# A change to a kernel

A Trainium2 kernel in raw Bass for eight cores. Each change is traced through the code before it is run; then its result is given, and at the end why.

## The inputs

From the reference program:

~~~python
D_MODEL = 1024
BATCH = 4
SEQ = 4096
DEPTH = 1
CONV_DIM = D_MODEL
CONV_GROUPS = 8
CONV_K = 3
MLSTM_HEADS = 4
MLSTM_DQK = 128
MLSTM_DV = 256
MLSTM_DIM = MLSTM_HEADS * MLSTM_DV
CHUNK = 128
D_FF = 2816
N_MOD = 6
EPS = 1e-6
IN_SIZES = (CONV_DIM, CONV_DIM, CONV_DIM,
            MLSTM_HEADS * MLSTM_DQK, MLSTM_HEADS * MLSTM_DQK,
            MLSTM_DIM, MLSTM_DIM, MLSTM_HEADS, MLSTM_HEADS,
            D_MODEL, D_MODEL)
N_IN = 3 * CONV_DIM + 2 * MLSTM_HEADS * MLSTM_DQK + 2 * MLSTM_DIM + 2 * MLSTM_HEADS + 2 * D_MODEL
F_GATE_OFFSET = 3 * CONV_DIM + 2 * MLSTM_HEADS * MLSTM_DQK + 2 * MLSTM_DIM + MLSTM_HEADS
kernel_name = "hybrid_conv_mlstm_adaln_block"
def setup_inputs(seed: int = 0) -> dict:
    key = jax.random.key(seed)
    ks = jax.random.split(key, 20)
    f32 = jnp.float32
    nrm = lambda k, shape, scale: jax.random.normal(k, shape, f32) * scale
    b_in = nrm(ks[6], (DEPTH, N_IN), 0.01)
    f_bias = jnp.linspace(3.0, 6.0, MLSTM_HEADS, dtype=f32)
    b_in = b_in.at[:, F_GATE_OFFSET:F_GATE_OFFSET + MLSTM_HEADS].add(f_bias)
    return {
        "x": nrm(ks[0], (BATCH, SEQ, D_MODEL), 1.0),
        "c": nrm(ks[1], (BATCH, D_MODEL), 1.0),
        "w_ada": nrm(ks[2], (DEPTH, D_MODEL, N_MOD * D_MODEL), 0.5 * D_MODEL ** -0.5),
        "b_ada": nrm(ks[3], (DEPTH, N_MOD * D_MODEL), 0.01),
        "g_norm_mix": 1.0 + nrm(ks[4], (DEPTH, D_MODEL), 0.05),
        "w_in": nrm(ks[5], (DEPTH, D_MODEL, N_IN), D_MODEL ** -0.5),
        "b_in": b_in,
        "conv_mix_w": nrm(ks[7], (DEPTH, CONV_K, CONV_DIM), CONV_K ** -0.5),
        "mlstm_head_g": 1.0 + nrm(ks[8], (DEPTH, MLSTM_HEADS, MLSTM_DV), 0.05),
        "w_proj_conv": nrm(ks[9], (DEPTH, CONV_DIM, D_MODEL), CONV_DIM ** -0.5),
        "w_proj_mlstm": nrm(ks[10], (DEPTH, MLSTM_DIM, D_MODEL), MLSTM_DIM ** -0.5),
        "w_out": nrm(ks[11], (DEPTH, D_MODEL, D_MODEL), D_MODEL ** -0.5),
        "g_norm_ffn": 1.0 + nrm(ks[12], (DEPTH, D_MODEL), 0.05),
        "w_up": nrm(ks[13], (DEPTH, D_MODEL, 2 * D_FF), D_MODEL ** -0.5),
        "conv_ffn_w": nrm(ks[14], (DEPTH, CONV_K, D_FF), CONV_K ** -0.5),
        "w_down": nrm(ks[15], (DEPTH, D_FF, D_MODEL), D_FF ** -0.5),
        "g_final": 1.0 + nrm(ks[16], (D_MODEL,), 0.05),
    }
~~~

## The kernel

This version passes the check below. Parts that the changes do not touch are left out, as marked.

~~~python
import numpy as np
import concourse.bass as bass
import concourse.mybir as mybir
from concourse.bass_utils import run_bass_kernel_spmd
from contextlib import ExitStack
F32 = mybir.dt.float32
BF16 = mybir.dt.bfloat16
AF = mybir.ActivationFunctionType
ALU = mybir.AluOpType
AX = mybir.AxisListType
D = 1024
DFF = 2816
# ... lines 13 to 17 left out
NPF = 16
# ... lines 19 to 29 left out
          [(C0 + i * 128, 128, 3072 + i * 128) for i in range(8)]]
TBS = [[(C0 - HAL, 512), (C0 - HAL + 512, 258), (C0 - HAL + 770, 258)], [(C0, 512), (C0 + 512, 512)]]
GROUPS = {"f": [[[0, 1, 2], [3, 4, 5], [6, 7, 8]], [[0, 1, 2, 3], [4, 5, 6, 7]]],
          "h2": [[[0, 1], [2, 3], [4, 5], [6, 7], [8]], [[0, 1], [2, 3], [4, 5], [6, 7]]]}
NCH = [9, 8]
T0S = [C0 - HAL, C0]
NT = C0 + 1024
XSEQ = [(c * 128, PLAST if c == NPF - 1 else 128) for c in range(NPF)] + [(2048 - HAL, HAL)] + [(2048 + i * 128, 128) for i in range(8)]
PGROUPS = [[0, 1], [2, 3, 4, 5], [6, 7, 8, 9], [10, 11, 12, 13], [14, 15]]
PGROUP_OF = {c: g for g, cs in enumerate(PGROUPS) for c in cs}
XF = [6, 7, 8, 0, 1, 2, 3, 4, 5]
def group_of(kind, st, c):
    return next(g for g, cs in enumerate(GROUPS[kind][st]) if c in cs)
def chunks_in(st, t0, n):
    return [c for c, (a, p, _) in enumerate(CHUNKS[st]) if a < t0 + n and t0 < a + p]
def groups_in(kind, st, t0, n):
    return sorted({group_of(kind, st, c) for c in chunks_in(st, t0, n)})
# ... lines 47 to 53 left out
def mix_orders(st):
    nb, nch = len(TBS[st]), NCH[st]
    fill, at, t = [], {}, 0.0
# ... lines 57 to 63 left out
    for c in range(nch):
        unit("v", c)
        if c == 0:
            fill.append((t, ("G5", st)))
# ... lines 68 to 73 left out
    for j in range(8):
        if st == 0 and j in ADA_AT:
            fill.append((t, ("ada", ADA_AT[j])))
# ... lines 77 to 86 left out
    for c in range(nch):
        m = max(first + c * period, at["v", c, 1] + 3.0)
        late = max(m + 15.0, gates_done + 3.0 + 2.0 * c)
        mem += [(m, ("S", c)), (m + 1.0, ("K", c)), (m + 4.0, ("X", c, 0)), (m + 4.01, ("X", c, 1)), (m + 7.0, ("P", c, 0)), (m + 8.0, ("P", c, 1)),
                (late, ("D", c, 0)), (late + 1.0, ("D", c, 1))]
    pe = [x for _, x in sorted(fill + mem, key=lambda e: e[0])]
    us = {"S": 0.3, "K": 0.3, "X": 0.45, "P": 0.25, "D": 0.25, "v": 1.71, "G5": 0.1, "ada": 2.0}
# ... lines 94 to 97 left out
    act = [(when[x], ("ev",) + x) for x in pe if x[0] in ("o", "x", "gc", "X", "G5")]
    dve = [(when[x], ("ev",) + x) for x in pe if x[0] in ("v", "S", "K", "P", "D", "c", "b", "G5", "ada")]
# ... lines 100 to 109 left out
    order = lambda v: [x for _, x in sorted(v, key=lambda e: e[0])]
    return pe, order(act), order(dve)
MIX = [mix_orders(0), mix_orders(1)]
FSEQ_PE = [("G1", 2), ("G2", 2), ("G3", 2), ("G5", 2), ("M", 0), ("M", 1), ("k", 0, 0), ("k", 1, 0), ("gs", 0), ("k", 2, 0), ("k", 3, 0),
           ("k", 0, 1), ("k", 1, 1), ("k", 2, 1), ("k", 3, 1)]
# ... lines 115 to 121 stand in the diff
        [("G0", 1), ("q", 0), ("G1", 1), ("q", 1), ("G2", 1), ("q", 2), ("G3", 1), ("q", 3), ("G4", 1), ("k", 0), ("k", 1), ("k", 2), ("k", 3)]]
NGC = {0: 9, 1: 8, 2: NPF}
PASSES = [[(0, None), (1, 0), (2, 1), (3, 2), (4, 3)], [(5, 4), (6, 5), (7, 6), (0, 7)]]
OUT_PE = [[("out", 0), ("out", 1), ("out", 2), ("out", 3), ("tr", 0), ("out", 4), ("out", 5), ("tr", 1), ("out", 6), ("out", 7), ("tr", 2), ("out", 8)],
          [("out", 0), ("out", 1), ("out", 2), ("out", 3), ("tr", 0), ("out", 4), ("out", 5), ("tr", 1), ("out", 6), ("out", 7), ("tr", 2)]]
OUT_ACT = [[("sq", 0), ("sq", 1), ("sq", 2), ("sq", 3), ("tr", 0), ("sq", 4), ("sq", 5), ("tr", 1), ("sq", 6), ("sq", 7), ("tr", 2), ("sq", 8)],
           [("sq", 0), ("sq", 1), ("sq", 2), ("sq", 3), ("tr", 0), ("sq", 4), ("sq", 5), ("tr", 1), ("sq", 6), ("sq", 7), ("tr", 2)]]
OUT_DVE = [[("out", 0), ("xn", 0), ("out", 1), ("out", 2), ("xn", 1), ("out", 3), ("xn", 2), ("tr", 0), ("out", 4), ("xn", 3), ("out", 5), ("xn", 4),
            ("tr", 1), ("out", 6), ("xn", 5), ("out", 7), ("xn", 6), ("tr", 2), ("out", 8), ("xn", 7), ("xn", 8)],
           [("out", 0), ("out", 1), ("xn", 0), ("out", 2), ("xn", 1), ("out", 3), ("xn", 2), ("tr", 0), ("out", 4), ("xn", 3), ("out", 5), ("xn", 4),
            ("tr", 1), ("out", 6), ("xn", 5), ("out", 7), ("xn", 6), ("tr", 2), ("xn", 7)]]
# ... lines 133 to 137 left out
def weight_tiles():
    out = {}
    for n in (2, 3):
        out["ada", n] = ("w_ada", n * TW, 8, 512)
    out["k", 0] = ("w_in", IN_K, 8, 512)
    for n in (0, 1):
        out["ada", n] = ("w_ada", n * TW, 8, 512)
    for st in range(2):
# ... lines 146 to 152 left out
        for h in range(2):
            for nm, o in (("x", IN_X), ("c", IN_C), ("b", IN_B)):
                out[nm, st, h] = ("w_in", o + h * TW, 8, 512)
            if st == 0:
                for n in (4 + 2 * h, 5 + 2 * h):
                    out["ada", n] = ("w_ada", n * TW, 8, 512)
# ... lines 159 to 188 left out
    def up(self, fam, *key, n=1):
        self.total[fam] = self.total.get(fam, 0) + n
        self.value[(fam,) + key] = self.total[fam]
        return self.sem(fam), n
    def at(self, fam, *key):
        return self.sem(fam), (1 if self.known is None else self.known[(fam,) + key])
# ... lines 195 to 200 left out
class Banks:
    def __init__(self, known):
        self.known, self.at, self.held, self.n, self.kept = known, {}, {}, 0, set()
    def _own(self, b, name, freed):
        before = self.held.get(b)
# ... lines 206 to 212 left out
        self.at[name] = b
# ... lines 214 to 219 left out
        self.at[name] = b
# ... lines 221 to 223 left out
        self.at[name] = b
        return b, self._own(b, name, freed)
    def of(self, name):
        return 0 if self.known is None else self.known[name]
class Slots:
# ... lines 229 to 235 left out
    def free(self, key, *behind):
        self.order.append((key, behind))
# ... lines 238 to 243 left out
def build(known):
    nc = bass.Bass("TRN2", target_bir_lowering=False)
    K = Ctx()
    K.nc = nc
    dram = lambda name, shape, kind="ExternalInput": nc.dram_tensor(name, list(shape), F32, kind=kind).ap()
    K.dr = {n: dram(n, s) for n, s in (
        ("xin", [4096, D]), ("pcol", [128, NPC]), ("bada_row", [1, 2048]), ("b_row", [1, 1536]), ("g_final", [1, D]),
        ("w_gate", [128, 64]), ("w_ada", [128, 12 * TW]), ("w_in", [128, 16 * TW]), ("w_proj_conv", [128, 2 * TW]),
        ("w_proj_mlstm", [128, 2 * TW]), ("w_out", [128, 2 * TW]), ("w_up_a", [128, 8 * DFF]), ("w_up_g", [128, 8 * DFF]),
        ("w_down", [128, 2 * 22 * 512]))}
    K.dr["y"] = dram("y", [2048, D], kind="ExternalOutput")
    with ExitStack() as es:
        K.T = Tally(nc, es, known and known["sem"])
        K.P = Banks(known and known["bank"])
        K.S = Slots(known and known["slot"])
# ... lines 259 to 264 left out
    return nc, {"sem": K.T.value, "bank": K.P.at, "slot": K.S.order}
# ... lines 266 to 269 left out
    K.identb = sb("identb", [128, 128], BF16)
    K.identf = sb("identf", [128, 128])
    K.maskf = sb("maskf", [128, 128])
    K.onesf = sb("onesf", [128, 128])
    K.onesb = sb("onesb", [128, 128], BF16)
    K.pcol = sb("pcol_t", [128, NPC])
    K.modc = sb("modc", [128, 48])
    K.G1 = sb("G1", [128, 8])
    K.G2 = sb("G2", [128, 8])
    K.bqs = sb("bqs", [128, 4])
    K.scol = sb("scol", [128, 8], BF16)
    K.scolbc = sb("scolbc", [128, 8, 128], BF16)
    K.wgate = sb("wgate", [128, 8, 8], BF16)
    K.gt1bc = sb("gt1bc", [128, D], BF16)
    K.gt2bc = sb("gt2bc", [128, D], BF16)
    K.gfinbc = sb("gfinbc", [128, D])
    K.bvbc = sb("bvbc", [128, D], BF16)
    K.C32 = sb("C32", [128, 4, 257])
    K.Cb = sb("Cb", [128, 4, 257], BF16)
    K.mcarry = sb("mcarry", [1, 4])
    K.uhalo = sb("uhalo", [128, 8, 2])
    K.ahalo = sb("ahalo", [128, NFF, 2])
    K.wslot = [sb(f"wslot{i}", [128, 8, 512], BF16) for i in range(NSLOT)]
    K.xt = [sb(f"xt{i}", [128, D])[:] for i in range(2)]
    K.xnb = [sb(f"xnb{i}", [128, D], BF16) for i in range(4)]
    K.sqj = sb("sqj", [128, D], BF16)
    K.stat = sb("stat", [128, 3 * 72])
    K.sml = [sb(f"sml{i}", [128, 12]) for i in range(2)]
    K.gmt = {n: sb("gm_" + n, [128, 64]) for n in ("abs", "e", "logf", "alpha", "b", "tmp", "wG", "sold", "dmin", "wGp", "wGpr")}
    K.gmr = {n: sb("gr_" + n, [1, 72]) for n in ("arow", "grow", "mb", "mp", "sold")}
    K.acol = sb("gm_acol", [128, 1])
    K.graw = sb("graw", [128, 16, 8])
    K.graws = sb("graws", [128, 9, 8])
    K.grow8 = sb("grow8", [128, 8])
    K.psum = es.enter_context(nc.psum_tensor("psum", [128, 8, 512], F32))
# ... lines 305 to 310 left out
    def at(region, o, shape, dt=F32):
        n = 1
        for s_ in shape[1:]:
            n *= s_
        b0 = off[region] + o
        if dt == BF16:
            v = flat[0:shape[0], b0 // 4:b0 // 4 + n // 2].bitcast(BF16)
        else:
            v = flat[0:shape[0], b0 // 4:b0 // 4 + n]
        if len(shape) == 3:
            v = v.rearrange("p (a b) -> p a b", b=shape[2])
        elif len(shape) == 4:
            v = v.rearrange("p (a b c) -> p a b c", b=shape[2], c=shape[3])
        return v
    K.hT = at("A", 0, [128, 8, NTP], BF16)
    K.sgoT = at("B", 0, [128, 8, NTP], BF16)
    K.qT = at("C", 0, [128, 4, NTP], BF16)
    K.kT = at("C", 8320, [128, 4, NTP], BF16)
    K.zT = at("C", 0, [128, 8, NTP], BF16)
    K.ktok = at("D", 0, [128, 9, 512], BF16)
    K.vaug = at("D", 9216, [128, 9, 4, 257], BF16)
    K.ycT = at("E", 0, [128, 8, NTP], BF16)
    K.x1 = at("D", 0, [128, 8, D])
    K.xt = K.xt + [at("C", i * 4096, [128, D]) for i in range(4)] + [at("A", i * 4096, [128, D]) for i in range(3)]
    K.xs = at("F", 0, [128, NTP])
    K.u = at("F", 4160, [128, NTP + 2])
    K.t3 = at("F", 8336, [128, NTP])
    K.sgf = [at("F", 0, [128, NTP]), at("F", 8336, [128, NTP])]
    K.Sm = [at("F", 12512 + i * 1024, [128, 4, 128], BF16) for i in range(2)]
    K.Xs = at("F", 14560, [128, 4, 257])
    K.sg = [at("F", i * 2080, [128, NTP], BF16) for i in range(2)]
    K.zc = [at("F", 4160 + i * 4160, [128, NTP]) for i in range(2)]
    K.badabc = at("F", 18688, [128, 512])
    K.act = ([at("B", j * 2080, [128, NTP], BF16) for j in range(8)] + [at("C", j * 2080, [128, NTP], BF16) for j in range(8)]
             + [at("F", j * 2080, [128, NTP], BF16) for j in range(6)])
    K.as_ = [at("F", 12480 + i * 4168, [128, NTP + 2]) for i in range(2)]
    K.t3f = [at("E", 16640 - 8320 + i * 4160, [128, NTP]) for i in range(2)]
    K.xnp = [at("D", i * 2048, [128, D], BF16) for i in range(13)] + [at("E", i * 2048, [128, D], BF16) for i in range(3)]
    K.kwp = at("B", 0, [128, 16, 512], BF16)
    K.hTp = [at("F", i * 8192, [128, 8, 512], BF16) for i in range(2)]
    K.MT = at("F", 0, [128, 8, 512], BF16)
    K.nsb = at("F", 16384, [128, 512])
    K.shn = [at("F", 18432 + i * 2048, [128, 512]) for i in range(2)]
    K.bkbc = at("E", 3 * 2048, [128, 512], BF16)
    K.shbc = at("E", 3 * 2048 + 1024, [128, 8, 128], BF16)
    K.rmsb = at("F", 16384, [128, NPF, 128], BF16)
    K.xnb = [t[:] for t in K.xnb] + [at("F", 8192 + i * 2048, [128, D], BF16) for i in range(4)] + [at("E", 9216, [128, D], BF16)]
# ... lines 358 to 361 left out
    K.wv = wv
    K.row = lambda n, c, w=1: K.gmr[n][0:1, c * 4:(c + w) * 4]
    names = ([("p", c) for c in range(NPF)] + [("f", st, i) for st in range(2) for i in range(NCH[st])]
             + [("h2", st, c) for st in range(2) for c in range(NCH[st])] + [("y", st, c) for st in range(2) for c in range(8)])
    K.stat_of = {n: i * 3 for i, n in enumerate(names)}
# ... lines 367 to 369 left out
    K.xnb_of, K.xnb_before, held = {}, {}, {}
    for name, i in seq:
        K.xnb_of[name] = i
        K.xnb_before[name] = held.get(i)
        held[i] = name
    K.xt_of, K.xt_before, held = {}, {}, {0: ("f", 0, 3), 1: ("f", 0, 4)}
    for n, name in enumerate([("r", 0, 0)] + [("f", 1, c) for c in range(8)]):
        K.xt_of[name] = n % 2
        K.xt_before[name] = held.get(n % 2)
# ... lines 379 to 384 left out
    kind, st, c = name
# ... lines 386 to 390 left out
def pe_program(K):
    pe, T, P, S, psum = K.nc.tensor, K.T, K.P, K.S, K.psum
# ... lines 393 to 402 left out
    def ada_cols(n):
        w = weights(("ada", n))
        b, olds = P.take(("ada", n), "dve_out")
        freed(olds)
        for cb in range(4):
            for k in range(8):
                ins = pe.matmul(psum[:, b, cb:cb + 1], lhsT=w[:, k, cb * 128:(cb + 1) * 128], rhs=K.scol[:, k:k + 1], start=(k == 0), stop=(k == 7))
        ins.then_inc(*T.up("psum", "ada", n))
    def ada_bcast(n):
# ... lines 412 to 416 left out
        ins.then_inc(*T.up("psum", "ada", n))
    def ada(n):
# ... lines 419 to 446 left out
    def unit_h(kind, name, st, key, col0, freed_by, blocks=None):
# ... lines 448 to 452 left out
    def prefix_keys(c):
# ... lines 454 to 464 left out
        ins.then_inc(*T.up("psum", "kp", c))
# ... lines 466 to 470 left out
        ins.then_inc(*T.up("psum", "gp", c))
    def shift_rows():
        pe.wait_ge(*T.at("shbc", 1))
        for k in range(8):
            ins = pe.matmul(psum[:, 7, NPF * 8:NPF * 8 + 8], lhsT=K.shbc[:, k, :], rhs=K.wgate[:, k, :], start=(k == 0), stop=(k == 7))
        ins.then_inc(*T.up("psum", "row8"))
        w = weights(("k", 0))
        b, olds = P.take(("row",), "dve_out")
        freed(olds)
        for k in range(8):
            ins = pe.matmul(psum[:, b, :], lhsT=K.shbc[:, k, :], rhs=w[:, k, :], start=(k == 0), stop=(k == 7))
        ins.then_inc(*T.up("psum", "row"))
# ... lines 483 to 492 left out
    def gate_step(kind, st):
# ... lines 494 to 512 left out
        elif kind == "G5":
# ... lines 514 to 516 left out
            pe.matmul(psum[:, b4, 0:ng], lhsT=K.onesf[0:1, :], rhs=K.row("mp", 0, NGC[st]), start=True, stop=True).then_inc(*T.up("psum", "g4", st))
            if st < 2:
# ... lines 519 to 521 left out
                pe.matmul(psum[:, b5, 0:ng], lhsT=K.onesf[0:1, :], rhs=K.row("sold", 0, NGC[st]), start=True, stop=True).then_inc(*T.up("psum", "g5", st))
# ... lines 523 to 528 left out
        P.kept = set(took.values())
# ... lines 530 to 545 left out
        P.kept = set()
# ... lines 547 to 590 left out
    def mem_A(st, c):
# ... lines 592 to 597 left out
        ins.then_inc(*T.up("psum", "S", st, c))
# ... lines 599 to 694 left out
        for kind, c in OUT_PE[st]:
# ... lines 696 to 712 left out
    def up(st):
        nb = len(TBS[st])
        for kind, j, part in UPSEQ[st]:
            if kind == "tr":
                h2_group(st, j)
                continue
            blocks = (range(1), range(1, nb), range(nb))[part]
            key = ("u" + kind, st, j // 4)
            unit_h("h2", key[:1] + (st, j), st, key, (j % 4) * 128, "act_out" if kind == "a" else "dve_out", blocks)
            if part > 0 and (j % 4 == 3 or j == NFF - 1):
                S.free(key, "psum", *key[:1], st, j, nb - 1)
    def down(st):
        main = [c for c in range(NCH[st]) if CHUNKS[st][c][1] == 128]
        for i in range(2):
# ... lines 727 to 739 left out
            for s in range(3):
                S.free(("dn", st, i, s), "psum", "dn", st, i, main[-1])
    pe.wait_ge(*T.at("scol", 0))
    for n in (2, 3):
        ada_cols(n)
        S.free(("ada", n), "psum", "ada", n)
    P.keep(7, ("gp",), "dve_out")
# ... lines 747 to 750 left out
    for g, cs in enumerate(PGROUPS):
        for c in cs:
            if 0 < g < len(PGROUPS) - 1 and c in cs[-2:]:
                prefix_group(g + 1, cs[-2:].index(c))
            prefix_keys(c)
# ... lines 756 to 765 stand in the diff
            front(0, i)
        elif kind == "gs":
            stage_gates(0)
        elif kind == "M":
            prefix_state(PASSES[i], FRONT_M if i == 1 else {})
        elif kind == "k":
# ... lines 772 to 774 left out
    S.free(("k", 0), "psum", "k", 0, 3, 2)
    for st in range(2):
        if st == 1:
            stage_gates(1)
        for kind, i in KSEQ[st]:
            if kind in "qk":
                unit_h("f", (kind, st, i), st, (kind, st), i * 128, "act_out")
                if i == 3:
                    S.free((kind, st), "psum", kind, st, 3, len(TBS[st]) - 1)
# ... lines 784 to 792 left out
def act_program(K):
    act, T, P, psum, pcol, modc = K.nc.scalar, K.T, K.P, K.psum, K.pcol, K.modc
# ... lines 795 to 809 left out
    def prefix_group(g):
        n = sum(XSEQ[c][1] for c in PGROUPS[g])
        if g >= 2:
            act.wait_ge(*T.at("psum", "gp", PGROUPS[g - 2][-1]))
        for k in (0, 3, 6):
            act.activation(out=K.hTp[g % 2][:, k, 0:n], in_=psum[:, P.of(("tr", "p", g, k)), 0:n], func=AF.Identity, scale=K.G1[:, k:k + 1])._wait_ge(
# ... lines 816 to 825 left out
    def evac(name, st, i, out, func, **kw):
        t0, n = TBS[st][i]
        act.activation(out=out[:, t0:t0 + n], in_=psum[:, P.of(name + (i,)), 0:n], func=func, **kw)._wait_ge(*T.at("psum", *name, i)).then_inc(*T.up("act_out", *name, i))
# ... lines 829 to 834 left out
    def gate_step(kind, st):
# ... lines 836 to 840 left out
        elif kind == "G1":
            act.activation(out=gr["grow"][:, 0:ng], in_=psum[0:1, P.of(("g1", st)), 0:ng], func=AF.Copy)._wait_ge(*T.at("psum", "g1", st)).then_inc(*T.up("act_out", "g1", st))
        elif kind == "G3":
            act.activation(out=gr["arow"][:, 0:ng], in_=psum[0:1, P.of(("g3", st)), 0:ng], func=AF.Copy)._wait_ge(*T.at("psum", "g3", st)).then_inc(*T.up("act_out", "g3", st))
        elif kind == "G4" and st < 2:
            act.activation(out=K.row("sold", 0, NGC[st]), in_=K.row("sold", 0, NGC[st]), func=AF.Exp)._wait_ge(*T.at("gate", "sold_in", st)).then_inc(*T.up("gate_act", "sold", st))
        elif kind == "G5":
# ... lines 848 to 850 left out
            act.activation(out=gm["sold"][:, 0:ng], in_=psum[:, P.of(("g5", st)), 0:ng], func=AF.Copy)._wait_ge(*T.at("psum", "g5", st)).then_inc(*T.up("act_out", "g5", st))
            act.activation(out=gm["wG"][:, 0:ng], in_=gm["tmp"][:, 0:ng], func=AF.Exp)._wait_ge(*T.at("gate", "tmp", st)).then_inc(*T.up("wG", st))
            act.activation(out=gm["dmin"][:, 0:ng], in_=gm["b"][:, 0:ng], func=AF.Exp, scale=-1.0)._wait_ge(*T.at("dve_out", "g4", st)).then_inc(*T.up("dmin", st))
    def prefix_state(accs):
        for _, fb in accs:
            if fb is None:
                act.activation(out=K.nsb, in_=psum[:, P.of(("Mn",)), :], func=AF.Copy)._wait_ge(*T.at("psum", "Mn")).then_inc(*T.up("act_out", "Mn"))
# ... lines 858 to 862 left out
    def need(*evs):
        for ev in evs:
            if T.new("act", ev):
                act.wait_ge(*ev)
# ... lines 867 to 965 left out
    def up(st):
        nb = len(TBS[st])
        for kind, j, part in UPSEQ[st]:
            if kind == "tr":
                h2_group(st, j)
            elif kind == "a":
                up_a(st, j, (range(1), range(1, nb), range(nb))[part])
# ... lines 973 to 989 left out
    for kind, i, *part in FSEQ_ACT:
# ... lines 991 to 993 left out
        elif kind == "f":
            if i == 0:
                act.wait_ge(*T.at("xn", "f", 0, 2))
# ... lines 997 to 999 left out
        elif kind == "k":
            if (i, part) == (0, [0]):
                act.wait_ge(*T.at("xn", "f", 0, 8))
# ... lines 1003 to 1020 left out
def dve_program(K):
# ... lines 1022 to 1029 left out
    def ada_cols(n):
        dve.tensor_tensor(out=modc[:, n * 4:n * 4 + 4], in0=psum[:, P.of(("ada", n)), 0:4], in1=pcol[:, PC_ADA + n * 4:PC_ADA + n * 4 + 4],
                          op=ALU.add)._wait_ge(*T.at("psum", "ada", n)).then_inc(*T.up("dve_out", "ada", n))
    def ada_bcast(n):
        dst, half = (K.gt1bc, n - 4) if n < 6 else (K.gt2bc, n - 10)
        dve.wait_ge(*T.at("bada", n))
        dve.tensor_tensor(out=dst[:, half * 512:(half + 1) * 512], in0=psum[:, P.of(("ada", n)), :], in1=K.badabc, op=ALU.add)._wait_ge(*T.at("psum", "ada", n)).then_inc(
            *T.up("dve_out", "ada", n))
    def need(*evs):
        for ev in evs:
            if T.new("dve", ev):
                dve.wait_ge(*ev)
    def ada(n):
        (ada_bcast if n in (4, 5, 10, 11) else ada_cols)(n)
    def gain(n, behind):
        dst, sc0, g0 = ((K.G1, 8, PC_GMIX), (K.G2, 32, PC_GFFN))[n - 1]
        dve.scalar_tensor_tensor(out=dst[:], in0=modc[:, sc0:sc0 + 8], scalar=1.0, in1=pcol[:, g0:g0 + 8], op0=ALU.add, op1=ALU.mult)._wait_ge(*T.at("dve_out", "ada", behind)).then_inc(
            *T.up("gain", n))
    def rstd(name, p):
        s = K.stat_of[name]
        dve.reciprocal(out=K.stat[0:p, s + 2:s + 3], in_=K.stat[0:p, s + 1:s + 2])._wait_ge(*T.at("sd", *name)).then_inc(*T.up("rs", *name))
        dve.wait_ge(*T.at("rs", *name))
        return K.stat[0:p, s + 2:s + 3]
    def norm(name, src, dst, p, behind=None):
        rs = rstd(name, p)
        if behind is not None:
            dve.wait_ge(*behind)
        dve.tensor_scalar(out=dst, in0=src, scalar1=rs, scalar2=None, op0=ALU.mult).then_inc(*T.up("xn", *name))
# ... lines 1058 to 1060 left out
    def transp(tag, dst, col0, n, G, sh0):
        two = tag[0] == "h2"
        for k in range(8):
# ... lines 1064 to 1066 left out
            b, c = P.of(("tr",) + tag + (last,)), 256 if two and k % 2 else 0
            dve.tensor_scalar(out=dst[:, k, col0:col0 + n], in0=psum[:, b, c:c + n], scalar1=G[:, k:k + 1], scalar2=modc[:, sh0 + k:sh0 + k + 1],
                              op0=ALU.mult, op1=ALU.add)._wait_ge(*T.at("psum", "tr", *tag, last)).then_inc(*T.up("dve_out", "tr", *tag, k))
    def prefix_group(g, half):
        n = sum(XSEQ[c][1] for c in PGROUPS[g])
        if g >= 2:
            need(T.at("psum", "gp", PGROUPS[g - 2][-1]))
        for k in ((1, 2), (4, 5, 7))[half]:
            dve.tensor_scalar(out=K.hTp[g % 2][:, k, 0:n], in0=psum[:, P.of(("tr", "p", g, k)), 0:n], scalar1=K.G1[:, k:k + 1], scalar2=None,
                              op0=ALU.mult)._wait_ge(*T.at("psum", "tr", "p", g, k)).then_inc(*T.up("dve_out", "tr", "p", g, k))
# ... lines 1077 to 1079 left out
    def front(st, g):
        c0, n = group_cols("f", st, g)
        transp(("f", st, g), K.hT, c0, n, K.G1, SH1)
    def h2_group(st, g):
        c0, n = group_cols("h2", st, g)
        transp(("h2", st, g), K.hT, c0, n, K.G2, SH2)
    def prefix_keys(c):
        p = XSEQ[c][1]
        rs = K.stat[0:p, K.stat_of["p", c] + 2:K.stat_of["p", c] + 3]
        need(T.at("rs", "p", c))
        dve.tensor_scalar(out=K.kwp[0:p, c, :], in0=psum[0:p, P.of(("kp", c)), :], scalar1=rs, scalar2=None, op0=ALU.mult)._wait_ge(
            *T.at("psum", "kp", c)).then_inc(*T.up("dve_out", "kp", c))
    def rs_of(c0, c1, p):
        a = K.stat_of["p", 0]
        return K.stat[0:p, a + c0 * 3:a + c1 * 3].rearrange("p (c s) -> p c s", s=3)[:, :, 2:3]
    def shift_cols(h):
        dve.tensor_copy(out=K.shbc[:, 4 * h:4 * h + 4, :], in_=modc[:, SH1 + 4 * h:SH1 + 4 * h + 4].rearrange("p (k o) -> p k o", o=1).to_broadcast([128, 4, 128]))._wait_ge(
            *T.at("dve_out", "ada", h)).then_inc(*T.up("shbc", h))
    def prefix_gates():
        b = 0 if P.known is None else 7
        dve.tensor_tensor(out=K.grow8[:], in0=psum[:, b, NPF * 8:NPF * 8 + 8], in1=pcol[:, PC_BG:PC_BG + 8], op=ALU.add)._wait_ge(*T.at("psum", "row8")).then_inc(
            *T.up("grow8"))
        for c0, c1, p in ((0, NPF - 1, 128), (NPF - 1, NPF, PLAST)):
            ins = dve.tensor_tensor(out=K.graw[0:p, c0:c1, :], in0=psum[0:p, b, c0 * 8:c1 * 8].rearrange("p (c g) -> p c g", g=8),
                                    in1=rs_of(c0, c1, p).to_broadcast([p, c1 - c0, 8]), op=ALU.mult)
        ins.then_inc(*T.up("dve_out", "gp"))
        dve.wait_ge(*T.at("dve_out", "gp"))
        need(T.at("grow8"))
        for c0, c1, p in ((0, NPF - 1, 128), (NPF - 1, NPF, PLAST)):
            ins = dve.tensor_tensor(out=K.graw[0:p, c0:c1, :], in0=K.graw[0:p, c0:c1, :],
                                    in1=K.grow8[0:p, :].rearrange("p (o g) -> p o g", o=1).to_broadcast([p, c1 - c0, 8]), op=ALU.add)
        ins.then_inc(*T.up("graw"))
    def key_row():
        dve.wait_ge(*T.at("bk"))
        dve.tensor_tensor(out=K.bkbc, in0=psum[:, P.of(("row",)), :], in1=K.bkbc, op=ALU.add)._wait_ge(*T.at("psum", "row")).then_inc(*T.up("dve_out", "row"))
    def gate_evac(raw, b, c0, c1, p):
        return dve.tensor_tensor(out=raw[0:p, c0:c1, :], in0=psum[0:p, b, c0 * 8:c1 * 8].rearrange("p (c g) -> p c g", g=8),
                                 in1=pcol[0:p, PC_BG:PC_BG + 8].rearrange("p (o g) -> p o g", o=1).to_broadcast([p, c1 - c0, 8]), op=ALU.add)
    def stage_gates(st):
        b = P.of(("gs", st))
# ... lines 1120 to 1125 left out
    def gate_step(kind, st):
        nch = NGC[st]
        ng = nch * 4
        gm, gr, row = K.gmt, K.gmr, K.row
# ... lines 1130 to 1132 left out
        def chain(ins, *what):
            ins.then_inc(*T.up("row", *what, st))
            dve.wait_ge(*T.at("row", *what, st))
        if kind == "G0":
            dve.scalar_tensor_tensor(out=v("abs"), in0=fg, scalar=-1.0, in1=fg, op0=ALU.mult, op1=ALU.max)._wait_ge(*(T.at("graw") if st == 2 else T.at("dve_out", "gs", st))).then_inc(*T.up("gate", "abs", st))
# ... lines 1138 to 1145 left out
        elif kind == "G2":
            dve.tensor_reduce(out=K.acol[0:ng, :], in_=psum[0:ng, P.of(("g2", st)), 0:128], axis=AX.X, op=ALU.max)._wait_ge(*T.at("psum", "g2", st)).then_inc(*T.up("gate", "g2", st))
# ... lines 1148 to 1162 left out
        elif kind == "G4":
            dve.wait_ge(*T.at("act_out", "g3", st))
            chain(dve.tensor_copy(out=row("mb", 0), in_=K.mcarry[:]), "b", 0)
            for c in range(nch):
                chain(dve.tensor_tensor(out=row("mp", c), in0=row("mb", c), in1=row("arow", c), op=ALU.max), "m", c)
                chain(dve.tensor_tensor(out=row("mb", c + 1), in0=row("mp", c), in1=row("grow", c), op=ALU.add), "b", c + 1)
                if st == 0 and c == 0:
                    chain(dve.tensor_scalar(out=row("mb", 1), in0=row("mb", 1), scalar1=pcol[0:1, PC_FLAG:PC_FLAG + 1], scalar2=None, op0=ALU.mult), "f")
            dve.tensor_copy(out=K.mcarry[:], in_=row("mb", nch)).then_inc(*T.up("gate", "mp", st))
            if st == 1:
                dve.wait_ge(*T.at("psum", "g5", 0))
            dve.tensor_tensor(out=row("sold", 0, nch), in0=row("mb", 0, nch), in1=row("mp", 0, nch), op=ALU.subtract).then_inc(*T.up("gate", "sold_in", st))
            dve.wait_ge(*T.at("gate_act", "sold", st))
            if st == 0:
                dve.tensor_scalar(out=row("sold", 1), in0=row("sold", 1), scalar1=pcol[0:1, PC_FLAG:PC_FLAG + 1], scalar2=None, op0=ALU.mult).then_inc(
                    *T.up("sold_row", st))
            else:
                dve.tensor_copy(out=K.mcarry[:], in_=row("mb", nch)).then_inc(*T.up("sold_row", st))
        elif kind == "G5":
            b4 = P.of(("g4", st))
            ins = dve.tensor_tensor(out=gm["tmp"][:, 0:ng], in0=gm["alpha"][:, 0:ng], in1=psum[:, b4, 0:ng], op=(ALU.add if st == 2 else ALU.subtract))._wait_ge(*T.at("psum", "g4", st))
# ... lines 1184 to 1187 left out
            dve.tensor_tensor(out=gm["b"][:, 0:ng], in0=gm["b"][:, 0:ng], in1=psum[:, b4, 0:ng], op=ALU.add)._wait_ge(*T.at("dve_out", "g0", st)).then_inc(*T.up("dve_out", "g4", st))
    def key_weights():
        dve.wait_ge(*T.at("wGp"))
        for c0, c1, p in ((0, NPF - 1, 128), (NPF - 1, NPF, PLAST)):
            v = lambda n: K.gmt[n][0:p, c0 * 4:c1 * 4].rearrange("p (c h) -> p c h", h=4)
            ins = dve.tensor_tensor(out=v("wGpr"), in0=v("wGp"), in1=rs_of(c0, c1, p).to_broadcast([p, c1 - c0, 4]), op=ALU.mult)
        ins.then_inc(*T.up("wGpr"))
        dve.wait_ge(*T.at("wGpr"))
    def weigh_keys(c):
        p = XSEQ[c][1]
        dve.tensor_tensor(out=heads(K.kwp[0:p, c, :], 128), in0=heads(K.kwp[0:p, c, :], 128), in1=over_heads(K.gmt["wGpr"][0:p, c * 4:c * 4 + 4], 128, p),
                          op=ALU.mult)._wait_ge(*T.at("row_add", c)).then_inc(*T.up("kwg", c))
    def prefix_state(accs):
        for _, fb in accs:
            if fb is None:
                continue
            dve.wait_ge(*T.at("shn", fb))
            dve.scalar_tensor_tensor(out=K.MT[:, fb, :], in0=psum[:, P.of(("M", fb)), :], scalar=K.G1[:, fb:fb + 1], in1=K.shn[fb % 2],
                                     op0=ALU.mult, op1=ALU.add)._wait_ge(*T.at("psum", "M", fb)).then_inc(*T.up("dve_out", "M", fb))
    def ones_v(st):
# ... lines 1208 to 1214 left out
    def state():
        dve.tensor_copy(out=K.C32[:, :, 256:257], in_=psum[:, P.of(("sn",)), 0:4].rearrange("p (h o) -> p h o", o=1))._wait_ge(*T.at("psum", "sn")).then_inc(*T.up("dve_out", "sn"))
        dve.wait_ge(*T.at("dve_out", "sn"))
        for h in range(4):
            dve.scalar_tensor_tensor(out=K.C32[:, h, 0:256], in0=K.bvbc[:, h * 256:(h + 1) * 256], scalar=K.C32[:, h, 256:257], in1=psum[:, P.of(("sC", h)), 0:256],
                                     op0=ALU.mult, op1=ALU.add)._wait_ge(*T.at("psum", "sC", h)).then_inc(*T.up("dve_out", "sC", h))
    def values(st, c, half):
        p = CHUNKS[st][c][1]
        dve.tensor_tensor(out=K.vaug[0:p, c, 2 * half:2 * half + 2, 0:256], in0=heads(psum[0:p, P.of(("v", st, c, half)), :], 256),
                          in1=heads(K.bvbc[0:p, half * 512:(half + 1) * 512], 256), op=ALU.add)._wait_ge(
            *T.at("psum", "v", st, c, half)).then_inc(*T.up("dve_out", "v", st, c, half))
    def mem_K(st, c):
        p = CHUNKS[st][c][1]
        dve.tensor_tensor(out=heads(K.ktok[0:p, c, :], 128), in0=heads(psum[0:p, P.of(("K", st, c)), :], 128),
                          in1=over_heads(K.gmt["wG"][0:p, c * 4:c * 4 + 4], 128, p), op=ALU.mult)._wait_ge(*T.at("psum", "K", st, c)).then_inc(*T.up("dve_out", "K", st, c))
    def mem_S(st, c):
        p = CHUNKS[st][c][1]
        if c >= 2:
            need(T.at("psum", "X", st, c - 2, 1))
        need(T.at("psum", "S", st, c))
        for h in range(4):
            ins = dve.scalar_tensor_tensor(out=K.Sm[c % 2][0:p, h, 0:p], in0=psum[0:p, P.of(("S", st, c)), h * 128:h * 128 + p],
                                           scalar=K.gmt["wG"][0:p, c * 4 + h:c * 4 + h + 1], in1=K.maskf[0:p, 0:p], op0=ALU.mult, op1=ALU.mult)
        ins.then_inc(*T.up("dve_out", "S", st, c))
    def mem_P(st, c, pair):
        need(T.at("Cb", st, c))
        for h in (pair * 2, pair * 2 + 1):
            dve.scalar_tensor_tensor(out=K.C32[:, h, :], in0=K.C32[:, h, :], scalar=K.gmt["sold"][:, c * 4 + h:c * 4 + h + 1],
                                     in1=psum[:, P.of(("P", st, c, h)), 0:257], op0=ALU.mult, op1=ALU.add)._wait_ge(
                *T.at("psum", "P", st, c, h)).then_inc(*T.up("dve_out", "P", st, c, h))
    def mem_d4(st, c):
# ... lines 1246 to 1248 left out
        dve.scalar_tensor_tensor(out=d4.rearrange("p (h o) -> p h o", o=1), in0=den, scalar=-1.0, in1=den, op0=ALU.mult, op1=ALU.max)._wait_ge(
# ... lines 1250 to 1252 left out
    def mem_f4(st, c):
# ... lines 1254 to 1257 left out
        dve.tensor_tensor(out=f4, in0=f4, in1=d4, op=ALU.mult)._wait_ge(*T.at("f4a", st, c)).then_inc(*T.up("f4", st, c))
    def mem_D(st, c, half):
# ... lines 1260 to 1262 left out
        dve.tensor_tensor(out=sgo, in0=psum[:, P.of(("D", st, c, half)), :].rearrange("p (k t) -> p k t", k=4)[:, :, 0:p], in1=sgo, op=ALU.mult)._wait_ge(
            *T.at("psum", "D", st, c, half)).then_inc(*T.up("dve_out", "D", st, c, half))
    def mix(st):
        nb, t0_ = len(TBS[st]), T0S[st]
        for kind, *a in MIX[st][2]:
# ... lines 1268 to 1271 left out
            elif kind == "sgo":
                j, = a
                dve.tensor_scalar(out=K.sgoT[:, j, t0_:NT], in0=K.sgf[j % 2][:, t0_:NT], scalar1=col(PC_GH + j), scalar2=None, op0=ALU.mult)._wait_ge(
# ... lines 1275 to 1281 left out
            elif kind == "u_out":
                j, = a
                if st == 0:
                    dve.tensor_scalar(out=K.u[:, 2 + t0_:2 + t0_ + HAL], in0=K.u[:, 2 + t0_:2 + t0_ + HAL], scalar1=flag, scalar2=None, op0=ALU.mult)._wait_ge(
                        *T.at("dve_out", "c", st, j, 0)).then_inc(*T.up("u_flag", j))
                dve.tensor_copy(out=K.uhalo[:, j, :], in_=K.u[:, NT:NT + 2])._wait_ge(*T.at("dve_out", "c", st, j, nb - 1)).then_inc(*T.up("uh", st, j))
            elif kind == "taps":
# ... lines 1289 to 1291 left out
                dve.scalar_tensor_tensor(out=K.t3[:, t0_:NT], in0=K.u[:, 1 + t0_:NT + 1], scalar=col(cw + 1), in1=K.t3[:, t0_:NT], op0=ALU.mult, op1=ALU.add)._wait_ge(
                    *T.at("tap2", st, j)).then_inc(*T.up("tap1", st, j))
                dve.scalar_tensor_tensor(out=K.t3[:, t0_:NT], in0=K.u[:, t0_:NT], scalar=col(cw), in1=K.t3[:, t0_:NT], op0=ALU.mult, op1=ALU.add)._wait_ge(
# ... lines 1295 to 1310 left out
            elif a[0] == "c":
# ... lines 1312 to 1314 left out
                dve.scalar_tensor_tensor(out=K.u[:, 2 + t0:2 + t0 + n], in0=psum[:, P.of(("c", st, j, i)), 0:n], scalar=col(PC_B + 16 + j),
                                         in1=K.xs[:, t0:t0 + n], op0=ALU.add, op1=ALU.mult)._wait_ge(*T.at("psum", "c", st, j, i)).then_inc(
                    *T.up("dve_out", "c", st, j, i))
            elif a[0] == "b":
# ... lines 1319 to 1321 left out
                dve.scalar_tensor_tensor(out=K.ycT[:, j, t0:t0 + n], in0=psum[:, P.of(("b", st, j, i)), 0:n], scalar=col(PC_B + 8 + j),
                                         in1=K.t3[:, t0:t0 + n], op0=ALU.add, op1=ALU.mult)._wait_ge(*T.at("psum", "b", st, j, i)).then_inc(
                    *T.up("dve_out", "b", st, j, i))
    def gate_out(st, i):
# ... lines 1326 to 1328 left out
        dve.tensor_tensor(out=w, in0=w, in1=K.gt1bc[:, i * 512:(i + 1) * 512].rearrange("p (o n) -> p o n", o=1).to_broadcast([128, 8, 512]),
                          op=ALU.mult)._wait_ge(*T.at(f"w{K.S.place[key]}", *key)).then_inc(*T.up("gated", *key))
    def gate_down(st, i, s):
# ... lines 1332 to 1334 left out
        dve.tensor_tensor(out=w, in0=w, in1=K.gt2bc[:, i * 512:(i + 1) * 512].rearrange("p (o n) -> p o n", o=1).to_broadcast([128, KS[s][1], 512]),
                          op=ALU.mult)._wait_ge(*T.at(f"w{K.S.place[key]}", *key)).then_inc(*T.up("gated", *key))
    def merge(st):
        for j in range(8):
            sg, zc = K.sg[j % 2], K.zc[j % 2]
            for i, (t0, n) in enumerate(TBS[st]):
                dve.wait_ge(*T.at("act_out", "gc", st, j, i))
                dve.tensor_tensor(out=zc[:, t0:t0 + n], in0=psum[:, P.of(("pc", st, j, i)), 0:n], in1=sg[:, t0:t0 + n], op=ALU.mult)._wait_ge(*T.at("psum", "pc", st, j, i)).then_inc(
# ... lines 1343 to 1345 left out
            for i, (t0, n) in enumerate(TBS[st]):
                dve.wait_ge(*T.at("act_out", "gm", st, j, i))
                dve.tensor_tensor(out=sg[:, t0:t0 + n], in0=psum[:, P.of(("pm", st, j, i)), 0:n], in1=sg[:, t0:t0 + n], op=ALU.mult)._wait_ge(*T.at("psum", "pm", st, j, i)).then_inc(
                    *T.up("dve_out", "pm", st, j, i))
                dve.tensor_tensor(out=K.zT[:, j, t0:t0 + n], in0=sg[:, t0:t0 + n], in1=zc[:, t0:t0 + n], op=ALU.add)._wait_ge(*T.at("dve_out", "pm", st, j, i)).then_inc(*T.up("z", st, j, i))
# ... lines 1351 to 1358 left out
    def out_proj(st):
        for kind, c in OUT_DVE[st]:
# ... lines 1361 to 1367 left out
            for i in range(2):
                need(T.at(f"r{c}", st, c))
                v = dst[:, i * 512:(i + 1) * 512]
                dve.tensor_tensor(out=v, in0=psum[0:CHUNKS[st][c][1], P.of(("out", st, c, i)), :], in1=v, op=ALU.add)._wait_ge(
                    *T.at("psum", "out", st, c, i)).then_inc(*T.up("dve_out", "out", st, c, i))
    def up_a(st, j, blocks):
# ... lines 1374 to 1381 left out
        if st == 0 and blocks[0] == 0:
            dve.tensor_scalar(out=a_s[:, 2 + t0_:2 + t0_ + HAL], in0=a_s[:, 2 + t0_:2 + t0_ + HAL], scalar1=flag, scalar2=None, op0=ALU.mult).then_inc(
# ... lines 1384 to 1387 left out
        dve.scalar_tensor_tensor(out=t3[:, e0:e1], in0=a_s[:, 1 + e0:1 + e1], scalar=col(cw + 1), in1=t3[:, e0:e1], op0=ALU.mult, op1=ALU.add)._wait_ge(*T.at("tapf2", st, j, blocks[-1])).then_inc(
            *T.up("tapf1", st, j, blocks[-1]))
        dve.scalar_tensor_tensor(out=t3[:, e0:e1], in0=a_s[:, e0:e1], scalar=col(cw), in1=t3[:, e0:e1], op0=ALU.mult, op1=ALU.add)._wait_ge(*T.at("tapf1", st, j, blocks[-1])).then_inc(
            *T.up("taps_f", st, j, blocks[-1]))
    def up_g(st, j, blocks):
        nb = len(TBS[st])
        t3 = K.t3f[j % 2]
        for i in blocks:
            t0, n = TBS[st][i]
            need(T.at("silu", st, j, 0 if j < 2 and i == 0 else nb - 1))
            dve.tensor_tensor(out=K.act[j][:, t0:t0 + n], in0=psum[:, P.of(("ug", st, j, i)), 0:n], in1=t3[:, t0:t0 + n], op=ALU.mult)._wait_ge(
                *T.at("psum", "ug", st, j, i)).then_inc(*T.up("dve_out", "ug", st, j, i))
    def up(st):
        nb = len(TBS[st])
        for kind, j, part in UPSEQ[st]:
            if kind == "tr":
                h2_group(st, j)
                continue
            blocks = (range(1), range(1, nb), range(nb))[part]
            if kind == "a":
                up_a(st, j, blocks)
            else:
                up_g(st, j, blocks)
                if j in GATE_AT:
                    gate_down(st, 0, GATE_AT[j])
    def down(st):
        main = [c for c in range(NCH[st]) if CHUNKS[st][c][1] == 128]
        for i in range(2):
            for n, c in enumerate(main):
                ci = c - (1 - st)
                xv = K.x1[:, ci, :]
                dve.tensor_tensor(out=xv[:, i * 512:(i + 1) * 512], in0=psum[:, P.of(("dn", st, i, c)), :], in1=xv[:, i * 512:(i + 1) * 512], op=ALU.add)._wait_ge(*T.at("psum", "dn", st, i, c)).then_inc(
                    *T.up("dve_out", "dn", st, i, c))
                if i == 1:
                    name = ("y", st, ci)
                    rs = rstd(name, 128)
                    if st == 0 and ci == 0:
                        dve.wait_ge(*T.at("gfin"))
                    dve.scalar_tensor_tensor(out=xv, in0=xv, scalar=rs, in1=K.gfinbc[:], op0=ALU.mult, op1=ALU.mult).then_inc(*T.up("y", st, ci))
# ... lines 1427 to 1442 left out
    dve.tensor_scalar(out=K.bqs[:], in0=pcol[:, PC_B + 24:PC_B + 28], scalar1=QS, scalar2=None, op0=ALU.mult)._wait_ge(*T.at("pcol")).then_inc(*T.up("bqs"))
    dve.tensor_copy(out=K.scolbc[:], in_=K.scol[:].rearrange("p (k o) -> p k o", o=1).to_broadcast([128, 8, 128]))._wait_ge(*T.at("scol", 0)).then_inc(*T.up("scolbc"))
    for n in (2, 3):
        ada_cols(n)
    gain(1, 3)
    dve.wait_ge(*T.at("gain", 1))
    for c in PGROUPS[0]:
        rstd(("p", c), XSEQ[c][1])
    prefix_group(0, 0)
    prefix_group(0, 1)
    for g, cs in enumerate(PGROUPS):
        for c in cs:
            if 0 < g < len(PGROUPS) - 1 and c in cs[-2:]:
                prefix_group(g + 1, cs[-2:].index(c))
            prefix_keys(c)
        if g == 0:
            prefix_group(1, 0)
            prefix_group(1, 1)
# ... lines 1461 to 1469 stand in the diff
            norm_xnb(("f", 0, i), K.xt[XF[i]][0:CHUNKS[0][i][1], :], CHUNKS[0][i][1])
        elif kind == "f":
# ... lines 1472 to 1479 stand in the diff
            weigh_keys(i)
        elif kind == "M":
            prefix_state(PASSES[i])
        else:
            gate_step(kind, i)
# ... lines 1485 to 1505 left out
def pool_program(K):
    pool, T, S, dr = K.nc.gpsimd, K.T, K.S, K.dr
    def weights(n):
        key = WORDER[n]
        name, t, kc, ncol = WT[key]
        i = S.place[key]
        if S.before(n) is not None:
            pool.wait_ge(*T.at(*S.before(n)))
        pool.dma_start(out=K.wslot[i][:].rearrange("p k n -> p (k n)")[:, 0:kc * ncol], in_=dr[name][:, t:t + kc * ncol], max_dma_last_dim=8192).then_inc(
            *T.up(f"w{i}", *key, n=16))
    def prefix_x(c):
        row0, p = XSEQ[c]
        pool.dma_start(out=K.xnp[c][0:p, :], in_=dr["xin"][row0:row0 + p, :]).then_inc(*T.up(f"xp{c}", n=16))
# ... lines 1519 to 1521 left out
    prefix_x(0)
    prefix_x(1)
    weights(2)
    pool.wait_ge(*T.at("pool0", "i"))
    pool.affine_select(out=K.identf[:], in_=K.identf[:], pattern=[[-1, 128]], compare_op=ALU.is_equal, fill=0.0, base=0, channel_multiplier=1).then_inc(
        *T.up("identf"))
    pool.memset(K.maskf[:], 1.0).then_inc(*T.up("pool0", "m"))
    pool.wait_ge(*T.at("pool0", "m"))
# ... lines 1530 to 1539 stand in the diff
    for n in (5, 6, 7):
        weights(n)
    pool.dma_start(out=K.bvbc[:], in_=dr["b_row"][:, 512:1536].partition_broadcast(128)).then_inc(*T.up("bv", n=16))
    pool.wait_ge(*T.at("sd", "p", NPF - 1))
    for c in range(NPF):
        p, a = XSEQ[c][1], K.stat_of["p", c] + 1
        ins = pool.tensor_scalar(out=K.rmsb[0:p, c, :], in0=K.onesf[0:p, :], scalar1=K.stat[0:p, a:a + 1], scalar2=None, op0=ALU.mult)
    ins.then_inc(*T.up("rmsb"))
    pool.wait_ge(*T.at("dve_out", "row"))
    for c in range(NPF):
        p = XSEQ[c][1]
        pool.tensor_tensor(out=K.kwp[0:p, c, :], in0=K.kwp[0:p, c, :], in1=K.bkbc[0:p, :], op=ALU.add).then_inc(*T.up("row_add", c))
    for n in range(8, len(WORDER)):
        weights(n)
def sp_program(K):
    sp, T, dr = K.nc.sync, K.T, K.dr
    def load_residual(st, c):
        _, p, row0 = CHUNKS[st][c]
        ci = c - (1 - st)
        if ci < 0:
            sp.wait_ge(*T.at("xn", "f", 0, 3))
# ... lines 1561 to 1568 left out
    def load_front(c):
# ... lines 1570 to 1572 left out
        sp.wait_ge(*(T.at("xn", "h2", 0, 0) if before[0] == "r" else T.at("xn", *before)))
        sp.dma_start(out=K.xt[i][0:p, :], in_=dr["xin"][row0:row0 + p, :]).then_inc(*T.up(f"x{i}", "f", 1, c, n=16))
    def bada(n, before):
# ... lines 1576 to 1578 left out
        else:
            sp.wait_ge(*T.at("dve_out", "ada", before))
# ... lines 1581 to 1586 left out
    sp.wait_ge(*T.at("xn", "f", 0, 8))
# ... lines 1588 to 1665 left out
~~~

## The check

Each version is built for the chip and then run in the instruction-level simulator with its race detector on. The run must end, and the outputs must be finite and agree with the reference within bounds. A version can fail by a data race, a semaphore race, a deadlock, NaN or inf, wrong values, a read of memory that it has not written, or a refusal by the build. The simulator fills memory that was never written with NaN and refuses most reads of bytes that still belong to an earlier tile.

## Change 1, to the kernel above

~~~diff
--- before.py
+++ after.py
@@ -115,7 +115,7 @@
 FRONT_M = {2: (0, 0), 4: (0, 1), 6: (1, 0), 8: (1, 1), 10: (2, 0), 12: (2, 1)}
 FSEQ_ACT = [("xn", 0), ("xn", 1), ("G0", 2), ("xn", 2), ("G1", 2), ("xn", 3), ("G3", 2), ("xn", 4), ("xn", 5), ("G5", 2), ("xn", 6), ("xn", 7), ("xn", 8),
             ("M", 0), ("f", 0), ("f", 1), ("f", 2), ("M", 1), ("k", 0, 0), ("k", 1, 0), ("k", 2, 0), ("k", 3, 0), ("k", 0, 1), ("k", 1, 1), ("k", 2, 1), ("k", 3, 1)]
-FSEQ_DVE = ([("G0", 2), ("G1", 2), ("xn", 0), ("G2", 2), ("row", 0), ("xn", 1), ("G4", 2), ("G5", 2)] + [("kw", c) for c in range(4)]
+FSEQ_DVE = ([("G0", 2), ("G1", 2), ("xn", 0), ("G2", 2), ("xn", 1), ("G4", 2), ("G5", 2)] + [("kw", c) for c in range(4)]
             + [e for c in range(4, NPF) for e in ([("kw", c)] + ([("xn", c // 2)] if c % 2 == 0 else []))]
             + [("xn", 8), ("M", 0), ("f", 0), ("f", 1), ("f", 2), ("M", 1), ("gs", 0)])
 KSEQ = [[("G0", 0), ("q", 0), ("G1", 0), ("q", 1), ("G2", 0), ("q", 2), ("G3", 0), ("q", 3), ("G4", 0), ("state", 0)],
@@ -756,10 +756,11 @@
         if g == 0:
             prefix_group(1, 0)
             prefix_group(1, 1)
-    for n in (0, 1):
-        ada_cols(n)
-        S.free(("ada", n), "psum", "ada", n)
-    shift_rows()
+        if g == 2:
+            for n in (0, 1):
+                ada_cols(n)
+                S.free(("ada", n), "psum", "ada", n)
+            shift_rows()
     P.kept = set()
     for kind, i, *part in FSEQ_PE:
         if kind == "f":
@@ -1461,9 +1462,11 @@
         if g + 1 < len(PGROUPS):
             for c in PGROUPS[g + 1]:
                 rstd(("p", c), XSEQ[c][1])
-    for n in (0, 1):
-        ada_cols(n)
-        shift_cols(n)
+        if g == 2:
+            for n in (0, 1):
+                ada_cols(n)
+                shift_cols(n)
+    key_row()
     prefix_gates()
     for kind, i in FSEQ_DVE:
         if kind == "xn":
@@ -1472,8 +1475,6 @@
             front(0, i)
         elif kind == "gs":
             stage_gates(0)
-        elif kind == "row":
-            key_row()
         elif kind == "kw":
             if i == 0:
                 key_weights()
@@ -1530,10 +1531,12 @@
     pool.affine_select(out=K.maskf[:], in_=K.maskf[:], pattern=[[1, 128]], compare_op=ALU.is_ge, fill=0.0, base=0, channel_multiplier=-1).then_inc(
         *T.up("maskf"))
     pool.dma_start(out=K.wgate[:].rearrange("p k n -> p (k n)"), in_=dr["w_gate"]).then_inc(*T.up("wgate", n=16))
-    for c in range(2, NPF):
+    for c in range(2, 10):
         prefix_x(c)
     weights(3)
     weights(4)
+    for c in range(10, NPF):
+        prefix_x(c)
     pool.dma_start(out=K.bkbc, in_=dr["b_row"][:, 0:512].partition_broadcast(128)).then_inc(*T.up("bk", n=16))
     for i, (_, p, row0) in enumerate(CHUNKS[0]):
         pool.dma_start(out=K.xt[XF[i]][0:p, :], in_=dr["xin"][row0:row0 + p, :]).then_inc(*T.up(f"xf{i}", n=16))
~~~

### Trace

1. The diff, hunk by hunk.
   - `FSEQ_DVE` loses `("row", 0)`.
   - PE: `ada_cols(0)`, `ada_cols(1)`, their `S.free` and `shift_rows()` move from after the prefix loop to the end of trip `g == 2`. This touches the ada banks, the `("row",)` bank, bank 7 columns 128..135, `shbc` and the weight slots.
   - DVE: `ada_cols`/`shift_cols` for 0 and 1 move to the end of trip `g == 2`. `key_row()` now stands after the whole loop, just before `prefix_gates()`.
   - DVE: the `"row"` branch goes.
   - Pool: `prefix_x(10..15)` now follows `weights(3)` and `weights(4)`.

2. Pool order. The queue now issues x 2..9, weights 3 and 4, x 10..15, then `bkbc`. By the printed dictionary, keys 0..4 begin ada 2, ada 3, k 0, ada 0, ada 1. Any wait from `S.before(3)` or `S.before(4)` could name only the frees of ada 2 and ada 3, which PE makes before the prefix loop. PE needs x 10..13 during `g == 2`, in `prefix_group(3, ...)`, and those loads depend on nothing PE does at that point or later. This closes.

3. `shbc` written earlier: does it land on live bytes? It is at E 3*2048+1024 = 7168, of size 8*128*2 = 2048, so 7168..9216. `xnp[13..15]` fill E 0..6144, `bkbc` fills 6144..7168, and the extra `xnb` starts at 9216. All are disjoint. PE's first read of it sits behind `pe.wait_ge(*T.at("shbc", 1))`. DVE increments `shbc` 0 and then 1 in program order, so the two halves are covered.

4. `ada_cols` on the two engines. PE writes `psum[:, b, 0:4]` and increments ada n. DVE's add waits `T.at("psum", "ada", n)`, and `shift_cols(h)` waits `T.at("dve_out", "ada", h)`. Both engines place these at the end of the same trip. Before that point DVE has done `prefix_keys(2..9)` interleaved with transposes that PE issued earlier, so no inversion appears here.

5. Bank 7. `shift_rows` writes columns 128..135 with `start=(k == 0)` between the gate groups of chunks 9 and 10. The Trainium skill's PSUM page says `first_mm` clears the written-bits over the bank, not data. A problem needs a group left open at that moment. PE program order puts `row8` between whole prefix calls, and nothing printed shows a `gp` group spanning chunks. The first matmul of each later group overwrites its own columns. The internals of `prefix_keys` are left out; the printed lines give no conflict. The bank's reader, `prefix_gates`, still comes after the loop and waits `row8`.

6. The `("row",)` bank. `shift_rows` does `b, olds = P.take(("row",), "dve_out")`, `freed(olds)`, writes all 512 columns and increments `psum row`. Its holder is released by `dve_out row`, which only `key_row` gives: `.then_inc(*T.up("dve_out", "row"))`. Formerly PE did this after the last prefix chunk, and DVE reached `key_row` early in `FSEQ_DVE`. Question: does PE now need that bank again before DVE can reach `key_row`?

7. PE takes after `shift_rows`. The remaining trips are `g = 3` (chunks 10, 11, 12, 13) and `g = 4` (14, 15).
   - Chunk 10: one `("kp", 10)` bank. Chunk 11: one `("kp", 11)` bank.
   - Chunk 12 is in `cs[-2:]` with `0 < 3 < 4`, so `prefix_group(4, 0)` comes first, then `("kp", 12)`.
   - Chunk 13: `prefix_group(4, 1)`, then `("kp", 13)`.
   - Group 4 has eight transposed blocks, named `("tr", "p", 4, k)` for k 0..7: ACT evacuates 0, 3, 6 and DVE 1, 2, 4, 5, 7.
   - Chunks 14 and 15: one `kp` bank each.

   The total is 6 kp names and 8 transpose names, 14 in all. PSUM has 8 banks, and `P.keep(7, ("gp",), "dve_out")` holds bank 7 out until `P.kept = set()` after the loop. So 14 names share banks 0..6.

8. Does the chooser skip the row bank? The bodies of the `Banks` methods are partly left out. The printed state is `held`, a counter `n` and `kept`. `row` is taken with the ordinary `take`, and nothing printed adds its bank to `kept`. A rotation over seven banks, which the counter `n` suggests, returns to that bank at the seventh take: kp 10, kp 11, four transposes if a half is four, then kp 12. In any event a return occurs within 14 takes, still before chunk 15's keys. `freed(olds)` then makes PE wait for the release named at the take, `dve_out row`.

9. DVE at the same time. After `shift_cols(1)`, DVE runs trip 3: `prefix_keys(10)`, `prefix_keys(11)`, its group 4 blocks, `prefix_keys(12)`, `prefix_keys(13)`, then trip 4 with 14 and 15. Each `prefix_keys(c)` waits `T.at("psum", "kp", c)`. Only after `prefix_keys(15)` does it reach `key_row()`. So `dve_out row` lies behind `psum kp 15`.

10. The cycle. PE is stopped at the reuse of the row bank (about kp 12) until `dve_out` reaches the value for `row`. DVE is stopped at `prefix_keys(12)` (or the block PE has not produced) until PE increments `psum`. Could the count on `dve_out` be met by other increments? `up` gives cumulative values in DVE program order, so `row`'s value includes kp 10..15, and it cannot be reached earlier. ACT does not increment `dve_out`, and Pool's `row_add` itself waits on `dve_out row`. Each side waits for the other on every schedule.

11. Remaining places. `bkbc` still arrives before use through `dve.wait_ge(*T.at("bk"))`. Pool's `kwp` additions follow `dve_out row`, which still follows all the `kp` writes. Removing the branch with its sequence entry leaves no stray `"row"` falling to `gate_step`.

12. Weighing: memory placement, loads and bank 7 close. The bank held by `row` from the middle of the prefix loop, with its release after the loop, is met on every schedule if the banks rotate. The reservation is the unprinted chooser body. The forecast is a hang, with PE waiting on `dve_out` and DVE on `psum`.

Verdict before the run: it deadlocks (chance of passing: 10 in 100).

### Result

The version deadlocked.

~~~text
DeadlockException: Deadlock detected!
simulate(): machine quiescent with 21 timeline(s) still parked — deadlock:
  core 0 I-10268: parked on SemWait { wait: SyncWait { sync_type: semaphore, id: 102, ant_name: Some("s_psum"), wait_mode: sem_ge_imm, wait_value: Some(67), wait_reg: None }, receive_overhead_ns: 7 }
  core 0 I-12190: parked on SemWait { wait: SyncWait { sync_type: semaphore, id: 108, ant_name: Some("s_dve_out"), wait_mode: sem_ge_imm, wait_value: Some(46), wait_reg: None }, receive_overhead_ns: 8 }
  core 0 I-12376: parked on SemWait { wait: SyncWait { sync_type: semaphore, id: 132, ant_name: Some("s_xn"), wait_mode: sem_ge_imm, wait_value: Some(9), wait_reg: None }, receive_overhead_ns: 0 }
  core 0 I-570: parked on SemWait { wait: SyncWait { sync_type: semaphore, id: 108, ant_name: Some("s_dve_out"), wait_mode: sem_ge_imm, wait_value: Some(46), wait_reg: None }, receive_overhead_ns: 12 }
  core 0 I-8975: parked on SemWait { wait: SyncWait { sync_type: semaphore, id: 102, ant_name: Some("s_psum"), wait_mode: sem_ge_imm, wait_value: Some(71), wait_reg: None }, receive_overhead_ns: 8 }
[cut]
~~~

## Trying a fix

Step 10's cycle: `s_dve_out` 46 is `row`, `s_psum` 67 is `kp` 12; the message is cut. The row bank needs release before chunk 10, so `key_row()` joins trip 2. Waits on `row8` and `dve_out row` then miss `gp` and `kp` 10 to 15; both move to chunk 15.

~~~diff
--- before.py
+++ after.py
@@ -1099,5 +1099,5 @@
     def prefix_gates():
         b = 0 if P.known is None else 7
-        dve.tensor_tensor(out=K.grow8[:], in0=psum[:, b, NPF * 8:NPF * 8 + 8], in1=pcol[:, PC_BG:PC_BG + 8], op=ALU.add)._wait_ge(*T.at("psum", "row8")).then_inc(
+        dve.tensor_tensor(out=K.grow8[:], in0=psum[:, b, NPF * 8:NPF * 8 + 8], in1=pcol[:, PC_BG:PC_BG + 8], op=ALU.add)._wait_ge(*T.at("psum", "gp", NPF - 1)).then_inc(
             *T.up("grow8"))
         for c0, c1, p in ((0, NPF - 1, 128), (NPF - 1, NPF, PLAST)):
@@ -1467,5 +1467,5 @@
                 ada_cols(n)
                 shift_cols(n)
-    key_row()
+            key_row()
     prefix_gates()
     for kind, i in FSEQ_DVE:
@@ -1549,5 +1549,5 @@
         ins = pool.tensor_scalar(out=K.rmsb[0:p, c, :], in0=K.onesf[0:p, :], scalar1=K.stat[0:p, a:a + 1], scalar2=None, op0=ALU.mult)
     ins.then_inc(*T.up("rmsb"))
-    pool.wait_ge(*T.at("dve_out", "row"))
+    pool.wait_ge(*T.at("dve_out", "kp", NPF - 1))
     for c in range(NPF):
         p = XSEQ[c][1]
~~~

DVE releases `row` before `prefix_keys(10)`, and its inputs need nothing later: the `bk` load has no wait on trip 3. The later counts cover the earlier ones on the same engine, so `row8` and `row` stay ordered, while the last gate columns and key writes become ordered too. The remaining risk is a left-out line that relied on `row` or `row8` coming after the loop; the printed ones are covered. Chance of passing: 85 in 100.

The patched version passed the check.

The run confirms that DVE's earlier `key_row()` ends the deadlock; the patched version was not run on a chip. It cures the fault. No run tested the two moved waits alone. "The row bank needs release before chunk 10" is too strict: PE's parked reuse is at kp 12. The miss of `gp` by `row8` held already before the patch, and it left only `gp` 15 open: DVE's wait for `kp` 15 in `prefix_keys(15)` already covers `gp` 10 to 14.

## Why change 1 failed

A bank's evacuation must not stand, in its engine's order, behind work that needs the take which reuses that bank, or anything that the producer issues after that take. The rule follows from the `freed(olds)` wait and DVE's program order. Before the change, `shift_rows()` followed every prefix take.

A second rule: a count does not cover what its engine does after it. `row8` and `row` once came after the last `gp` and `kp`. Moved into trip 2, `row8` no longer covers PE's later bank 7 writes; with `key_row()` there too, `row` no longer covers DVE's later `kwp` writes.

The waits are the program's own, so a chip would hang too: the Trainium skill's hang page names unsatisfiable semaphore waits as a cause.

The trace in hindsight. Steps 6, 7 and 10 hold and decided it. Step 8 rested on left-out `Banks` lines and "if a half is four"; the message fits its seventh take. Its "In any event a return occurs within 14 takes" claims too much, since only a rotation forces the return.

Step 5 is false in "the printed lines give no conflict". Its reader "waits `row8`", but `row8` is now `psum` 57, while gp 15 would be 78, one past kp 15. Thus `prefix_gates` could read bank 7 before gp 15 lands (not seen in the run, since the deadlock comes first), and step 12's "bank 7 close" falls with it. The patched version waits for `T.at("psum", "gp", NPF - 1)` there.

Step 9 is false in "its group 4 blocks, `prefix_keys(12)`, `prefix_keys(13)`": blocks 1 and 2 precede kp 12, and 4, 5, 7 come between 12 and 13.

Step 2's slot claim rested on unprinted lines and was not tested by itself.

To carry over. When a PSUM producer moves earlier into a loop that rotates banks, count the takes until its bank returns and check that the releasing engine reaches the evacuation without needing the returning take or any of the producer's work after it. Check also which later writes the producer's semaphore value, and the evacuation's, used to cover.
